# A change to a kernel

A Trainium2 kernel in Tile. Each change is traced through the code before it is run; then its result is given, and at the end why.

## The inputs

From the reference program:

~~~python
D_MODEL = 2048
BATCH = 1
SEQ = 256
DEPTH = 1
DEC_BATCH = 1
DEC_SEQ = 32
PAST_LEN = 256
CHUNK = 64
MIX_WIDTH = D_MODEL
GLA_WIDTH = MIX_WIDTH // 2
FOX_WIDTH = MIX_WIDTH - GLA_WIDTH
GLA_HEADS = 4
GLA_DV = GLA_WIDTH // GLA_HEADS
GLA_DK = GLA_DV // 2
GLA_RANK = 16
GLA_TAU = 16.0
FOX_HD = 128
FOX_HEADS = FOX_WIDTH // FOX_HD
FOX_QBLK = 128
D_FF = 4 * D_MODEL
EPS = 1e-6
PROJ_SIZES = (GLA_HEADS * GLA_DK, GLA_HEADS * GLA_DK, GLA_WIDTH, GLA_RANK, GLA_WIDTH,
              FOX_WIDTH, FOX_WIDTH, FOX_WIDTH, FOX_HEADS)
PROJ_WIDTH = 2 * GLA_HEADS * GLA_DK + 2 * GLA_WIDTH + GLA_RANK + 3 * FOX_WIDTH + FOX_HEADS
kernel_name = "hymba_gla_fox_stream_step"
_drawn_inputs = setup_inputs
def setup_inputs(seed: int = 0) -> dict:
    key = jax.random.key(seed)
    ks = jax.random.split(key, 20)
    def nrm(k, shape, scale=1.0):
        return jax.random.normal(k, shape, jnp.float32) * scale
    def gain(k, shape):
        return 1.0 + 0.05 * jax.random.normal(k, shape, jnp.float32)
    return {
        "x_prompt": nrm(ks[0], (BATCH, SEQ, D_MODEL)),
        "x_sample": nrm(ks[1], (DEC_BATCH, DEC_SEQ, D_MODEL)),
        "cache_fox_k": nrm(ks[2], (DEPTH, DEC_BATCH, PAST_LEN, FOX_HEADS, FOX_HD)),
        "cache_fox_v": nrm(ks[3], (DEPTH, DEC_BATCH, PAST_LEN, FOX_HEADS, FOX_HD)),
        "cache_fox_logf": jax.nn.log_sigmoid(nrm(ks[4], (DEPTH, DEC_BATCH, PAST_LEN, FOX_HEADS)) + 2.0),
        "state_gla": nrm(ks[5], (DEPTH, DEC_BATCH, GLA_HEADS, GLA_DK, GLA_DV), 0.5),
        "g_mix_pre": gain(ks[6], (DEPTH, D_MODEL)),
        "w_in": nrm(ks[7], (DEPTH, D_MODEL, PROJ_WIDTH), D_MODEL ** -0.5),
        "w_gla_gate_up": nrm(ks[8], (DEPTH, GLA_RANK, GLA_HEADS * GLA_DK), GLA_RANK ** -0.5),
        "b_gla_gate": nrm(ks[9], (DEPTH, GLA_HEADS * GLA_DK), 0.1),
        "b_fox_f": nrm(ks[10], (DEPTH, FOX_HEADS), 0.1),
        "g_gla_onorm": gain(ks[11], (DEPTH, GLA_WIDTH)),
        "w_out": nrm(ks[12], (DEPTH, MIX_WIDTH, D_MODEL), MIX_WIDTH ** -0.5),
        "g_mix_post": gain(ks[13], (DEPTH, D_MODEL)),
        "g_mlp_pre": gain(ks[14], (DEPTH, D_MODEL)),
        "w_mlp_up": nrm(ks[15], (DEPTH, D_MODEL, D_FF), D_MODEL ** -0.5),
        "w_mlp_down": nrm(ks[16], (DEPTH, D_FF, D_MODEL), D_FF ** -0.5),
        "g_mlp_post": gain(ks[17], (DEPTH, D_MODEL)),
    }
def setup_inputs(seed=0):
    import zlib
    import numpy as np
    out = dict(_drawn_inputs(seed))
    spreads = {}
    factors = {}
    for name, (base, spread) in spreads.items():
        noise = np.random.default_rng([zlib.crc32(name.encode()), seed]).standard_normal(out[name].shape)
        drawn = base * np.exp(spread * noise) if base else spread * noise
        out[name] = __import__('jax').numpy.asarray(drawn.astype(out[name].dtype))
    for name, factor in factors.items():
        out[name] = (out[name] * factor).astype(out[name].dtype)
    return out
~~~

## The kernel

This version passes the check below. Parts that the changes do not touch are left out, as marked.

~~~python
from collections import deque
from contextlib import ExitStack, nullcontext
import concourse.bass as bass
import concourse.tile as tile
from concourse import bass_utils, mybir
from concourse._compat import with_exitstack
F32 = mybir.dt.float32
F32R = mybir.dt.float32r
I32 = mybir.dt.int32
AF = mybir.ActivationFunctionType
ALU = mybir.AluOpType
AX = mybir.AxisListType
P = 128
D = 2048
KT = D // P
SEQ = 256
DEC = 32
PAST = 256
T = SEQ + DEC
CHUNK = 64
GH, DK, DV = 4, 128, 256
RANK = 16
TAU = 16.0
FH, HD = 8, 128
DFF = 4 * D
EPS = 1e-6
NEG = 1e30
C_QG, C_KG, C_VG, C_LR, C_RG, C_QF, C_KF, C_VF, C_FL = 0, 512, 1024, 2048, 2064, 3088, 4112, 5136, 6160
FL0 = 96
CW = 512
WARM = 8
LEAD = 4
VECTORS = (("pre", 16), ("post", 16), ("mpre", 16), ("mpost", 16), ("on", 8), ("bg", 4))
KP = 2
NO = CW // P
NP = KT // KP
@with_exitstack
def hymba_step(
    ctx: ExitStack,
    tc: tile.TileContext,
    x_prompt, x_sample, x_t, vectors, w_small, b_fox, cache_kt, cache_v, cache_logft, state_gla,
    w_in, w_gate_up, w_out, w_up, w_down,
    y_prompt, y_sample, fk_t, fv_p, fl_t, st_p, fv_s, st_s,
):
    nc = tc.nc
    V, S, G, PE = nc.vector, nc.scalar, nc.gpsimd, nc.tensor
    const = ctx.enter_context(tc.tile_pool(name="const", bufs=1))
    actp = ctx.enter_context(tc.tile_pool(name="actp", bufs=1))
    resp = ctx.enter_context(tc.tile_pool(name="resp", bufs=1))
    wst = ctx.enter_context(tc.tile_pool(name="wst", bufs=4))
    wsp = ctx.enter_context(tc.tile_pool(name="wsp", bufs=4))
    dram = ctx.enter_context(tc.tile_pool(name="dram", bufs=1, space=bass.MemoryType.DRAM))
    ps = ctx.enter_context(tc.tile_pool(name="ps", bufs=4, space=bass.MemoryType.PSUM))
    with tc.high_priority():
        S.preload_act_table_set("natural_log_exp_and_others")
    def soon(offset=400):
        return tc.high_priority(offset=min(offset, tc.cur_priority))
    def accum():
        return ps.tile([P, 512], F32, name="acc", tag="acc", bufs=4)
    def aux():
        return ps.tile([P, 512], F32, name="aux", tag="aux", bufs=4)
    ones = const.tile([P, P], F32, name="ones")
    ones_r = const.tile([P, P], F32R, name="ones_r")
    eps_t = const.tile([P, 1], F32, name="eps_t")
    ident = const.tile([P, P], F32, name="ident")
    with tc.high_priority():
        V.memset(ones, 1.0)
        V.memset(ones_r.bitcast(F32), 1.0)
        V.memset(eps_t, EPS)
# ... lines 70 to 76 left out
    vec = const.tile([P, r0], F32, name="vec")
    def vcol(nm, k):
        return vec[:, rows[nm] + k:rows[nm] + k + 1]
    chunks = []
    low_first = [p for p in range(NP)]
    high_first = low_first[NP // 2:] + low_first[:NP // 2]
    Wi = w_in[0]
    z_order = [("qg", 0, C_QG), ("kg", 0, C_KG), ("vg", 0, C_VG), ("vg", 1, C_VG + CW)]
    for g in range(2):
        z_order += [("qf", g, C_QF + g * CW), ("kf", g, C_KF + g * CW), ("vf", g, C_VF + g * CW)]
    z_order += [("rg", 0, C_RG), ("rg", 1, C_RG + CW)]
    for nm, i, c0 in z_order:
        chunks.append((Wi[:, c0:c0 + CW], high_first if (nm, i) == ("rg", 1) else low_first))
    nz = len(z_order)
    NC = D // CW
    for j in range(NC):
        chunks.append((w_out[0][:, j * CW:(j + 1) * CW], high_first))
    NB = DFF // D
    for b in range(NB):
        for j in range(NC):
            chunks.append((w_up[0][:, b * D + j * CW:b * D + (j + 1) * CW], low_first))
        for j in range(NC):
            chunks.append((w_down[0][b * D:(b + 1) * D, j * CW:(j + 1) * CW], low_first))
    staged, sent, ready, held = {}, {}, {}, {}
    def stage(i):
        if i >= NP * len(chunks) or i in staged:
            return
        src, order = chunks[i // NP]
        k0 = order[i % NP] * KP
        st = wst.tile([P, KP, CW], F32, name="wstage", tag="wstage")
        n = 1 if i == 0 else KP
        with soon() if i >= NP else nullcontext():
            for a in range(0, KP, n):
                sent[i] = nc.sync.dma_start(out=st[:, a:a + n, :], in_=src[(k0 + a) * P:(k0 + a + n) * P, :]
                                            .rearrange("(k p) c -> p k c", p=P))
        staged[i] = st
    def split(i):
        if i >= NP * len(chunks) or i in ready:
            return
        stage(i)
        st = staged[i]
        hi = wsp.tile([P, KP, CW], F32R, name="whi", tag="whi")
        lo = wsp.tile([P, KP, CW], F32R, name="wlo", tag="wlo")
        with ExitStack() as when:
            if i >= NP:
                when.enter_context(soon())
            if i in held:
                for ins in held[i]:
                    when.enter_context(tc.issue_after(ins))
            n = 1 if i == 0 else KP
            for a in range(0, KP, n):
                for ins in held.get((i, a), ()):
                    when.enter_context(tc.issue_after(ins))
                S.copy(out=hi[:, a:a + n, :], in_=st[:, a:a + n, :])
                V.tensor_tensor(out=lo[:, a:a + n, :], in0=st[:, a:a + n, :], in1=hi[:, a:a + n, :].bitcast(F32),
                                op=ALU.subtract)
        ready[i] = hi, lo
    background = deque()
    def tick(n=1):
        for _ in range(n):
            for _ in range(len(background)):
                g = background.popleft()
                r = next(g, None)
                if r is not None:
                    background.append(g)
                if r is not False:
                    break
    def drain():
        while background:
            tick()
    def gemm(ci, a_hi, a_lo, steps=1, ahead=2, own=0, done=None, then={}):
        accs = [accum() for _ in range(NO)]
        def products(p, o):
            hi, lo = ready[ci * NP + p]
            sl, out = slice(o * P, (o + 1) * P), accs[o][:, 0:T]
            for kk in range(KP):
                k = chunks[ci][1][p] * KP + kk
                PE.matmul(out=out, lhsT=hi[:, kk, sl], rhs=a_hi[k], start=(p == 0 and kk == 0), stop=False)
                PE.matmul(out=out, lhsT=hi[:, kk, sl], rhs=a_lo[k], start=False, stop=False)
                PE.matmul(out=out, lhsT=lo[:, kk, sl], rhs=a_hi[k], start=False,
                          stop=(p == NP - 1 and kk == KP - 1))
        for p in range(NP - own):
            i = ci * NP + p
            split(i)
            for n in range(1, ahead + 1):
                stage(i + n + 1)
                if ahead == 2 or p + n < NP + 2:
                    split(i + n)
            for o in range(NO):
                products(p, o)
            if p in then:
                background.append(then[p]())
            tick(steps)
        for p in range(NP - own, NP):
            split(ci * NP + p)
        for o in range(NO if own else 0):
            for p in range(NP - own, NP):
                products(p, o)
            done(o, accs[o])
        return accs
    def act_tiles():
        hi = [actp.tile([P, T], F32R, name=f"ah{k}", tag=f"ah{k}") for k in range(KT)]
        lo = [actp.tile([P, T], F32R, name=f"al{k}", tag=f"al{k}") for k in range(KT)]
        return hi, lo
    def rstd(tile_, ms, n, out):
        v, r, t = tile_(), tile_(), tile_()
        S.activation(out=r, in_=ms, func=AF.Ln, scale=1.0 / n, bias=eps_t)
        V.tensor_scalar(out=v, in0=ms, scalar1=1.0 / n, scalar2=EPS, op0=ALU.mult, op1=ALU.add)
        S.activation(out=r, in_=r, func=AF.Exp, scale=-0.5)
        V.scalar_tensor_tensor(out=t, in0=r, scalar=-0.5, in1=v, op0=ALU.mult, op1=ALU.mult)
        V.tensor_tensor(out=t, in0=t, in1=r, op=ALU.mult)
        V.scalar_tensor_tensor(out=out, in0=t, scalar=1.5, in1=r, op0=ALU.add, op1=ALU.mult)
    def tok_tile():
        return const.tile([P, 3], F32, name="tok", tag="tok", bufs=4)
    def broadcast_tokens(r, out):
        for t in range(3):
            n = P if t < 2 else DEC
            PE.matmul(out=out[:, t * P:t * P + n], lhsT=r[0:n, t:t + 1].broadcast_to([n, P]), rhs=ident[0:n, 0:n],
                      start=True, stop=True)
    def token_sums(pn, parts):
        for i, sq in enumerate(parts):
            last = i == len(parts) - 1
            with ExitStack() as high:
                if not last:
                    high.enter_context(soon())
                PE.matmul(out=pn[:, 0:1], lhsT=sq[:, 0:P], rhs=ones[:, 0:1], start=(i == 0), stop=False)
                for c in range(4):
                    PE.matmul(out=pn[32 * c:32 * c + DEC, 2:3], lhsT=sq[:, SEQ:T], rhs=ones[:, 0:1],
                              start=False, stop=False)
                mm = PE.matmul(out=pn[:, 1:2], lhsT=sq[:, P:SEQ], rhs=ones[:, 0:1], start=False, stop=last)
        return mm
    csc = dram.tile([FH, SEQ + PAST + DEC], F32, name="csc")
    xT2 = [resp.tile([P, 2, T], F32, name=f"xT{k}", tag=f"r{k}") for k in range(KT // 2)]
    xT = [xT2[k // 2][:, k % 2, :] for k in range(KT)]
    rstd0 = const.tile([P, T], F32, name="rstd0")
    with ExitStack() as zc:
        zp = zc.enter_context(tc.tile_pool(name="zp", bufs=1))
        def t288():
            return zp.tile([P, T], F32, name="t288", tag="t288", bufs=13)
        def t384():
            return fox["pool"].tile([P, 384], F32, name="t384", tag="t384", bufs=4)
        h_hi, h_lo = act_tiles()
        xc = ExitStack()
        xin = xc.enter_context(tc.tile_pool(name="xin", bufs=1))
        xs = xin.tile([DEC, D], F32, name="xs")
        xn = [xin.tile([P, 2, CW], F32, name=f"xn{q}") for q in range(4)]
        def x_pair(i):
            nc.sync.dma_start(out=xT2[i], in_=x_t[:, 2 * i:2 * i + 2, :])
        with tc.high_priority():
            S.dma_start(out=xT[0], in_=x_t[:, 0, :])
            S.dma_start(out=vec, in_=vectors)
            stage(0)
            nc.sync.dma_start(out=xT[1], in_=x_t[:, 1, :])
            for i in range(1, 4):
                x_pair(i)
                stage(i)
            x_pair(4)
        ssq = xin.tile([P, 3, 4], F32, name="ssq")
        V.memset(ssq, 0.0)
        junk = xin.tile([P, 512], F32, name="junk", tag="junk")
        def warm_up(n):
            w = aux()
            for _ in range(n):
                PE.matmul(out=w[:, 0:P], lhsT=ones, rhs=ones, start=True, stop=True)
        warm_up(WARM)
        def x_tiles():
            hi = None
            for k in range(KT):
                if k % 2 == 0 and k >= 10:
                    x_pair(k // 2)
                g = vcol("pre", k)
                with tc.issue_after(hi.ins) if k else nullcontext():
                    hi = S.activation(out=h_hi[k], in_=xT[k], func=AF.Copy, scale=g)
                V.scalar_tensor_tensor(out=h_lo[k], in0=xT[k], scalar=g, in1=h_hi[k].bitcast(F32),
                                       op0=ALU.mult, op1=ALU.subtract)
                held[(0, 1) if k == 0 else (k // 2, 0)] = [hi.ins]
                if k == 0:
                    split(0)
                yield True
        def sums():
            for q in range(4):
                cs = slice(q * CW, (q + 1) * CW)
                with tc.issue_after(sent[5 + q].ins):
                    nc.sync.dma_start(out=xn[q], in_=x_prompt[0][:, cs].rearrange("(t p) c -> p t c", p=P))
                    if q == 0:
                        nc.sync.dma_start(out=xs, in_=x_sample[0])
                yield True
            for q in range(4):
                for t in range(2):
                    S.activation(out=junk, in_=xn[q][:, t, :], func=AF.Square, accum_out=ssq[:, t, q:q + 1])
                S.activation(out=junk[0:DEC, :], in_=xs[:, q * CW:(q + 1) * CW], func=AF.Square,
                             accum_out=ssq[0:DEC, 2, q:q + 1])
                yield True
        background.append(x_tiles())
        tick(LEAD)
        def input_norm():
            ms = tok_tile()
            V.tensor_reduce(out=ms, in_=ssq, axis=AX.X, op=ALU.add)
            r = tok_tile()
            rstd(tok_tile, ms, D, r)
            pb = aux()
            broadcast_tokens(r, pb)
            V.tensor_copy(out=rstd0, in_=pb[:, 0:T])
        def evac(acc, scale=1.0):
            z = zp.tile([P, T], F32, name="zt", tag="zt", bufs=22)
            with soon():
                V.scalar_tensor_tensor(out=z, in0=acc[:, 0:T], scalar=scale, in1=rstd0, op0=ALU.mult, op1=ALU.mult)
            return z
        z = {}
        accs = gemm(0, h_hi, h_lo, 2, then={5: sums})
        drain()
        input_norm()
        z["qg", 0] = [evac(a) for a in accs]
        xc.close()
        glc = ExitStack()
        glp = glc.enter_context(tc.tile_pool(name="glp", bufs=1))
        def o_tile(k, name="oT"):
            return zp.tile([P, T], F32, name=f"{name}{k}", tag=f"oT{k}")
        oT = [o_tile(k) for k in range(8)]
        wsm = zp.tile([P, KT, RANK + FH], F32, name="wsm")
        bfx = zp.tile([P, 1], F32, name="bfx")
        cl = zp.tile([P, PAST], F32, name="cl")
        with nc.allow_non_contiguous_dma(reason="narrow columns"), tc.issue_after(sent[NP].ins):
            nc.sync.dma_start(out=wsm, in_=w_small)
            nc.sync.dma_start(out=bfx[FL0:FL0 + FH, :], in_=b_fox.rearrange("o h -> h o"))
            nc.sync.dma_start(out=cl[FL0:FL0 + FH, :], in_=cache_logft)
        pick = zp.tile([P, P], F32, name="pick")
        G.memset(pick, 0.0)
        for at, c0, n in ((0, 0, RANK), (32, 0, RANK), (64, 0, RANK), (FL0, RANK, FH)):
            for q in range(4):
                G.tensor_tensor(out=pick[:, at:at + n], in0=pick[:, at:at + n],
                                in1=ident[:, 32 * q + c0:32 * q + c0 + n], op=ALU.add)
        wgu = glp.tile([P, GH * DK], F32, name="wgu")
        wgr = glp.tile([P, GH * DK], F32R, name="wgr")
        G.memset(wgr.bitcast(F32), 0.0)
        for q in (0, 32, 64):
            S.dma_start(out=wgu[q:q + RANK, :], in_=w_gate_up[0])
            S.copy(out=wgr[q:q + RANK, :], in_=wgu[q:q + RANK, :])
        V.tensor_tensor(out=wgr[32:32 + RANK, :], in0=wgu[32:32 + RANK, :], in1=wgr[32:32 + RANK, :].bitcast(F32),
                        op=ALU.subtract)
        am = glp.tile([P, P], F32, name="am")
        G.memset(am, 1.0)
        G.affine_select(out=am, in_=am, compare_op=ALU.is_ge, fill=0.0, base=0, pattern=[[1, P]],
                        channel_multiplier=-1)
        G.memset(am[0:CHUNK, CHUNK:P], 0.0)
        smask = glp.tile([P, T], F32, name="smask")
        G.memset(smask, 1.0)
        for n in range(5):
            G.memset(smask[:, n * CHUNK:n * CHUNK + 1], 0.0)
        att_t = [glp.tile([P, 3, P], F32, name=f"att{i}") for i in range(GH)]
        ats_t = [glp.tile([DEC, DEC], F32, name=f"ats{i}") for i in range(GH)]
        for i in range(GH):
            G.memset(att_t[i], 0.0)
            G.memset(ats_t[i], 0.0)
        zr = glp.tile([P, T], F32R, name="zr")
        G.memset(zr.bitcast(F32), 0.0)
        def log_sigmoid(out, in_, bias, n0, n1, w, pool_t):
            e, u, l = pool_t(), pool_t(), pool_t()
            sl = (slice(n0, n1), slice(0, w))
            S.activation(out=e[sl], in_=in_, func=AF.Abs, bias=bias)
            S.activation(out=e[sl], in_=e[sl], func=AF.Exp, scale=-1.0)
            V.tensor_scalar(out=u[sl], in0=e[sl], scalar1=1.0, scalar2=None, op0=ALU.add)
            S.activation(out=l[sl], in_=u[sl], func=AF.Ln)
            V.scalar_tensor_tensor(out=u[sl], in0=u[sl], scalar=-1.0, in1=e[sl], op0=ALU.add, op1=ALU.subtract)
            V.tensor_tensor(out=l[sl], in0=l[sl], in1=u[sl], op=ALU.subtract)
            V.tensor_scalar(out=u[sl], in0=in_, scalar1=bias, scalar2=0.0, op0=ALU.add, op1=ALU.min)
            V.tensor_tensor(out=out, in0=u[sl], in1=l[sl], op=ALU.subtract)
        FL = slice(FL0, FL0 + FH)
        lf = zp.tile([P, T], F32, name="lf")
        cc = zp.tile([P, SEQ + PAST + DEC], F32, name="cc")
        cq = zp.tile([P, 2, FH], F32, name="cq")
        cqs = zp.tile([P, 2], F32, name="cqs")
        cS = zp.tile([P, 2, PAST + DEC], F32, name="cS")
        def small_tile():
            wr = wsp.tile([P, KT, 32], F32, name="wr", tag="whi")
            G.memset(wr, 0.0)
            V.tensor_tensor(out=wr[:, :, 0:RANK + FH], in0=wsm,
                            in1=vec[:, 0:KT].unsqueeze(2).broadcast_to([P, KT, RANK + FH]), op=ALU.mult)
            acc = aux()
            for k in range(KT):
                q = 32 * (k % 4)
                PE.matmul(out=acc[q:q + 32, 0:T], lhsT=wr[:, k, :], rhs=xT[k], start=(k < 4), stop=(k >= KT - 4))
            zq = t288()
            V.tensor_tensor(out=zq, in0=acc[:, 0:T], in1=rstd0, op=ALU.mult)
            zs = aux()
            PE.matmul(out=zs[:, 0:T], lhsT=pick, rhs=zq, start=True, stop=True)
            for q in (0, 32):
                S.copy(out=zr[q:q + RANK, :], in_=zs[q:q + RANK, 0:T])
            rs = slice(64, 64 + RANK)
            S.copy(out=zr[rs, :], in_=zs[rs, 0:T])
            V.tensor_tensor(out=zr[rs, :], in0=zs[rs, 0:T], in1=zr[rs, :].bitcast(F32), op=ALU.subtract)
            log_sigmoid(lf[FL, :], zs[FL, 0:T], bfx[FL, :], FL0, FL0 + FH, T, t288)
            G.dma_start(out=fl_t, in_=lf[FL, :])
            on = t288()
            V.memset(on, 1.0)
            V.tensor_tensor_scan(out=cc[FL, 0:SEQ], data0=on[FL, 0:SEQ], data1=lf[FL, 0:SEQ], initial=0.0,
                                 op0=ALU.mult, op1=ALU.add)
            V.tensor_tensor_scan(out=cc[FL, SEQ:SEQ + PAST], data0=on[FL, 0:PAST], data1=cl[FL, 0:PAST],
                                 initial=0.0, op0=ALU.mult, op1=ALU.add)
            V.tensor_tensor_scan(out=cc[FL, SEQ + PAST:], data0=on[FL, 0:DEC], data1=lf[FL, SEQ:T],
                                 initial=cc[FL, SEQ + PAST - 1:SEQ + PAST], op0=ALU.mult, op1=ALU.add)
            G.dma_start(out=csc, in_=cc[FL, :])
            pq = aux()
# ... lines 380 to 382 left out
            for g in range(2):
                for h in range(4):
                    hp = slice(32 * h, 32 * h + DEC)
                    row = csc[4 * g + h:4 * g + h + 1, :]
                    G.dma_start(out=cS[hp, g, :], in_=row[:, SEQ:].broadcast_to([DEC, PAST + DEC]))
                    with nc.allow_non_contiguous_dma(reason="a column"):
                        G.dma_start(out=cqs[hp, g:g + 1], in_=row[:, SEQ + PAST:].rearrange("o q -> q o"))
            for h in range(4):
                hp = slice(32 * h, 32 * h + DEC)
                G.affine_select(out=cS[hp, :, PAST:], in_=cS[hp, :, PAST:], compare_op=ALU.is_ge, fill=NEG, base=0,
                                pattern=[[0, 2], [-1, DEC]], channel_multiplier=1)
        def to_tokens(src, dst):
            pt = aux()
            for t in range(3):
                n = P if t < 2 else DEC
                PE.transpose(out=pt[0:n, t * P:(t + 1) * P], in_=src[:, t * P:t * P + n], identity=ident)
            S.copy(out=dst[:, 0:2, :], in_=pt[:, 0:2 * P].rearrange("p (t c) -> p t c", c=P))
            S.copy(out=dst[0:DEC, 2, :], in_=pt[0:DEC, 2 * P:3 * P])
        def gla_head(h):
            pg = aux()
            PE.matmul(out=pg[:, 0:T], lhsT=wgr[:, h * DK:(h + 1) * DK], rhs=zr, start=True, stop=True)
            qT, kT = z["qg", 0][h], z["kg", 0][h]
            b = t288()
            log_sigmoid(b, pg[:, 0:T], vcol("bg", h), 0, P, T, t288)
            V.tensor_tensor_scan(out=b, data0=smask, data1=b, initial=0.0, op0=ALU.mult, op1=ALU.add)
            e1, e2, e3 = t288(), o_tile(8 + h, "ki"), o_tile(12 + h, "ke")
            bl = b[:, 0:SEQ].rearrange("p (n c) -> p n c", c=CHUNK)
            G.tensor_tensor(out=e3[:, 0:SEQ].rearrange("p (n c) -> p n c", c=CHUNK),
                            in0=bl[:, :, CHUNK - 1:CHUNK].broadcast_to([P, 4, CHUNK]), in1=bl, op=ALU.subtract)
            G.tensor_tensor(out=e3[:, SEQ:T], in0=b[:, T - 1:T].broadcast_to([P, DEC]), in1=b[:, SEQ:T],
                            op=ALU.subtract)
            S.activation(out=e1, in_=b, func=AF.Exp, scale=1.0 / TAU)
            S.activation(out=e2, in_=b, func=AF.Exp, scale=-1.0 / TAU)
            S.activation(out=e3, in_=e3, func=AF.Exp, scale=1.0 / TAU)
            dec = glp.tile([P, 5], F32, name="dec", tag="dec", bufs=GH)
            G.tensor_copy(out=dec[:, 0:4], in_=e1[:, CHUNK - 1:SEQ:CHUNK])
            G.tensor_copy(out=dec[:, 4:5], in_=e1[:, T - 1:T])
            qi, ki, ke = t288(), e2, e3
            V.scalar_tensor_tensor(out=qi, in0=qT, scalar=DK ** -0.5, in1=e1, op0=ALU.mult, op1=ALU.mult)
            V.tensor_tensor(out=ki, in0=kT, in1=e2, op=ALU.mult)
            G.tensor_tensor(out=ke, in0=kT, in1=e3, op=ALU.mult)
            yield True
            c0, c1, c2, c3 = (slice(n * CHUNK, (n + 1) * CHUNK) for n in range(4))
            kd = glp.tile([P, 2 * CHUNK], F32, name="kd", tag="kd", bufs=2)
            kp, q3 = kd[:, 0:CHUNK], kd[:, CHUNK:]
            V.tensor_scalar_mul(out=kp, in0=ke[:, c0], scalar1=dec[:, 1:2])
            V.tensor_scalar_mul(out=q3, in0=qi[:, c3], scalar1=dec[:, 2:3])
            kf = glp.tile([P, T], F32, name="kf", tag="kf", bufs=2)
            G.tensor_tensor(out=dec[:, 2:3], in0=dec[:, 2:3], in1=dec[:, 3:4], op=ALU.mult)
            G.tensor_scalar_mul(out=kf[:, c0], in0=kp, scalar1=dec[:, 2:3])
            G.tensor_scalar_mul(out=kf[:, c1], in0=ke[:, c1], scalar1=dec[:, 2:3])
            G.tensor_scalar_mul(out=kf[:, c2], in0=ke[:, c2], scalar1=dec[:, 3:4])
            G.tensor_copy(out=kf[:, 3 * CHUNK:T], in_=ke[:, 3 * CHUNK:T])
            pa = aux()
            for t in range(3):
                n = P if t < 2 else DEC
                sl = slice(t * P, t * P + n)
                PE.matmul(out=pa[0:n, sl], lhsT=ki[:, sl], rhs=qi[:, sl], start=True, stop=True)
            at, ats = att_t[h], ats_t[h]
            V.copy_predicated(out=at[:, 0:3:2, :], mask=am.bitcast(I32).unsqueeze(1).broadcast_to([P, 2, P]),
                              data=pa[:, 0:SEQ].rearrange("p (t c) -> p t c", c=P))
            V.copy_predicated(out=ats, mask=am[0:DEC, 0:DEC].bitcast(I32), data=pa[0:DEC, SEQ:T])
            px = aux()
            lower, upper = slice(0, CHUNK), slice(CHUNK, P)
            for rows_, cols, keys, queries in (
                (lower, c0, kp, qi[:, c2]), (upper, c0, ke[:, c1], qi[:, c2]),
                (lower, c1, kp, q3), (upper, c1, ke[:, c1], q3),
                (lower, c2, ke[:, c0], qi[:, c1]), (lower, c3, ke[:, c2], qi[:, c3]),
            ):
                PE.matmul(out=px[rows_, cols], lhsT=keys, rhs=queries, start=True, stop=True)
            S.copy(out=at[:, 1, :], in_=px[:, 0:P])
            S.copy(out=at[lower, 0:3:2, upper], in_=px[lower, P:SEQ].rearrange("p (t c) -> p t c", c=CHUNK))
            kN = glp.tile([P, 3, DK], F32, name="kNg", tag="kNg", bufs=GH)
            to_tokens(kf, kN)
            s_in = glp.tile([P, DV], F32, name="s_in", tag="s_in", bufs=GH)
            S.dma_start(out=s_in, in_=state_gla[0, 0, h])
            yield True
            while ("vg", h // 2) not in z:
                yield False
            vN = glp.tile([P, 3, DV], F32, name="vNg", tag="vNg", bufs=2)
            for j in range(2):
                to_tokens(z["vg", h // 2][2 * (h % 2) + j], vN[:, :, j * P:(j + 1) * P])
            yield True
            pk = aux()
            for t in range(2):
                PE.matmul(out=pk[:, 0:DV], lhsT=kN[:, t, :], rhs=vN[:, t, :], start=(t == 0), stop=(t == 1))
            PE.matmul(out=pk[:, DV:], lhsT=kN[0:DEC, 2, :], rhs=vN[0:DEC, 2, :], start=True, stop=True)
            fin = [glp.tile([P, DV], F32, name="gst", tag="gst", bufs=3) for _ in range(2)]
            S.copy(out=fin[0], in_=pk[:, 0:DV])
            V.scalar_tensor_tensor(out=fin[1], in0=s_in, scalar=dec[:, 4:5], in1=pk[:, DV:], op0=ALU.mult, op1=ALU.add)
            G.dma_start(out=st_p[0, 0, h], in_=fin[0])
            G.dma_start(out=st_s[0, 0, h], in_=fin[1])
            yield True
            sq = [t288(), t288()]
            for j in range(2):
                o = aux()
                vs = slice(j * P, (j + 1) * P)
                PE.matmul(out=o[:, 0:SEQ], lhsT=vN[:, 0, vs], rhs=at[:, 0:2, :], start=True, stop=False)
                PE.matmul(out=o[:, P:SEQ], lhsT=vN[:, 1, vs], rhs=at[:, 2, :], start=False, stop=False)
                PE.matmul(out=o[:, SEQ:T], lhsT=vN[0:DEC, 2, vs], rhs=ats, start=False, stop=False)
                PE.matmul(out=o[:, SEQ:T], lhsT=s_in[:, vs], rhs=qi[:, SEQ:T], start=False, stop=True)
                S.activation(out=sq[j], in_=o[:, 0:T], func=AF.Square)
                V.tensor_copy(out=oT[2 * h + j], in_=o[:, 0:T])
            G.tensor_tensor(out=sq[0], in0=sq[0], in1=sq[1], op=ALU.add)
            yield True
            pn = aux()
            hi, lo = (zp.tile([P, T], F32R, name="sqr", tag="t288", bufs=13) for _ in range(2))
            S.copy(out=hi, in_=sq[0])
            V.tensor_tensor(out=lo, in0=sq[0], in1=hi.bitcast(F32), op=ALU.subtract)
            PE.matmul(out=pn[:, 0:T], lhsT=ones_r, rhs=hi, start=True, stop=False)
            PE.matmul(out=pn[:, 0:T], lhsT=ones_r, rhs=lo, start=False, stop=True)
            r = t288()
            rstd(t288, pn[:, 0:T], DV, r)
            for j in range(2):
                k = 2 * h + j
                V.scalar_tensor_tensor(out=oT[k], in0=oT[k], scalar=vcol("on", k), in1=r,
                                       op0=ALU.mult, op1=ALU.mult)
            yield True
        fox = {}
        def fox_group(g):
            hs = slice(4 * g * HD, (4 * g + 4) * HD)
            kc = fox["pool"].tile([P, 4, PAST + DEC], F32, name="kc", tag="kc")
            vc = fox["pool"].tile([P, 2, 4 * HD], F32, name="vc", tag="vc")
            S.dma_start(out=kc[:, :, 0:PAST], in_=cache_kt[4 * g:4 * g + 4].rearrange("h d s -> d h s"))
            S.dma_start(out=vc, in_=cache_v[0, 0].rearrange("(t p) h d -> p t (h d)", p=P)[:, :, hs])
            cP = fox["pool"].tile([P, 4, SEQ], F32, name="cP", tag="cP")
            G.dma_start(out=cP, in_=csc[4 * g:4 * g + 4, 0:SEQ].unsqueeze(0).broadcast_to([P, 4, SEQ]))
            cD = fox["pool"].tile([P, 4, P], F32, name="cD", tag="cD")
# ... lines 511 to 513 left out
            vN = fox["pool"].tile([P, 3, 4 * HD], F32, name="vN", tag="vN")
            fox.update(kc=kc, vc=vc, cP=cP, cD=cD, vN=vN, heads=0)
        def fox_head(g, j):
            h = 4 * g + j
            qT, kT = z["qf", g][j], z["kf", g][j]
            hs = slice(j * HD, (j + 1) * HD)
            vN = fox["vN"][:, :, hs]
            cP, cD = fox["cP"], fox["cD"]
# ... lines 522 to 525 left out
            mx = zp.tile([P, 2], F32, name="mx", tag="mx", bufs=3)
            sm = zp.tile([P, 2], F32, name="sm", tag="sm", bufs=3)
            pT = t384()
            blocks = ((slice(0, P), cD), (slice(P, P + SEQ), cP))
            for i, (bs, ck) in enumerate(blocks):
                V.scalar_tensor_tensor(out=s[:, bs], in0=pa[:, bs], scalar=cq[:, i, h:h + 1], in1=ck[:, j, :],
                                       op0=ALU.add, op1=ALU.subtract)
                V.tensor_reduce(out=mx[:, i:i + 1], in_=s[:, bs], axis=AX.X, op=ALU.max, negate=True)
                S.activation(out=s[:, bs], in_=s[:, bs], func=AF.Exp, bias=mx[:, i:i + 1],
                             accum_out=sm[:, i:i + 1])
            V.reciprocal(out=sm, in_=sm)
            for i, (bs, _) in enumerate(blocks):
                G.tensor_scalar_mul(out=s[:, bs], in0=s[:, bs], scalar1=sm[:, i:i + 1])
            G.dma_start(out=fk_t[h], in_=kT)
            yield True
            pp = aux()
            for i in range(3):
                PE.transpose(out=pp[:, i * P:(i + 1) * P], in_=s[:, i * P:(i + 1) * P], identity=ident)
            V.tensor_copy(out=pT, in_=pp[:, 0:384])
            yield True
            while ("vf", g) not in z:
                yield False
            to_tokens(z["vf", g][j], vN)
            fox["heads"] += 1
            yield True
            po = aux()
            PE.matmul(out=po[:, 0:SEQ], lhsT=vN[:, 0, :], rhs=pT[:, 0:SEQ], start=True, stop=False)
            PE.matmul(out=po[:, P:SEQ], lhsT=vN[:, 1, :], rhs=pT[:, SEQ:384], start=False, stop=True)
            S.copy(out=oT[8 + h][:, 0:SEQ], in_=po[:, 0:SEQ])
            yield True
        def fox_sample(g):
            keys = fox["kc"]
            for j in range(4):
                S.copy(out=keys[:, j, PAST:], in_=z["kf", g][j][:, SEQ:T])
                yield True
            ps_ = aux()
            for j in range(4):
                PE.matmul(out=ps_[32 * j:32 * j + DEC, 0:T], lhsT=z["qf", g][j][:, SEQ:T], rhs=keys[:, j, :],
                          start=True, stop=True)
            s = t288()
            mx = zp.tile([P, 1], F32, name="mxs", tag="mxs", bufs=2)
            sm = zp.tile([P, 1], F32, name="sms", tag="sms", bufs=2)
            V.scalar_tensor_tensor(out=s, in0=ps_[:, 0:T], scalar=cqs[:, g:g + 1], in1=cS[:, g, :],
                                   op0=ALU.add, op1=ALU.subtract)
            V.tensor_reduce(out=mx, in_=s, axis=AX.X, op=ALU.max, negate=True)
            S.activation(out=s, in_=s, func=AF.Exp, bias=mx, accum_out=sm)
            V.reciprocal(out=sm, in_=sm)
            V.tensor_scalar_mul(out=s, in0=s, scalar1=sm)
            yield True
            pp = aux()
            for t in range(3):
                n = P if t < 2 else DEC
                PE.transpose(out=pp[0:n, t * P:(t + 1) * P], in_=s[:, t * P:t * P + n], identity=ident)
            pT = t384()
            V.tensor_copy(out=pT[:, 0:2 * P], in_=pp[:, 0:2 * P])
            V.tensor_copy(out=pT[0:DEC, 2 * P:384], in_=pp[0:DEC, 2 * P:384])
            yield True
            while fox["heads"] < 4:
                yield False
            po = aux()
            for t in range(3):
                for j in range(4):
                    hs = slice(j * HD, (j + 1) * HD)
                    os_ = slice(32 * j, 32 * j + DEC)
                    rows_, values = (slice(0, P), fox["vc"][:, t, hs]) if t < 2 else (slice(0, DEC), fox["vN"][0:DEC, 2, hs])
                    PE.matmul(out=po[os_, 0:HD], lhsT=pT[rows_, t * P + 32 * j:t * P + 32 * j + DEC], rhs=values,
                              start=(t == 0), stop=(t == 2))
            oN = t288()
            S.copy(out=oN[:, 0:HD], in_=po[:, 0:HD])
            PE.transpose(out=po[:, HD:2 * HD], in_=oN[:, 0:HD], identity=ident)
            for j in range(4):
                S.copy(out=oT[8 + 4 * g + j][:, SEQ:T], in_=po[:, HD + 32 * j:HD + 32 * j + DEC])
            hd = slice(4 * g, 4 * g + 4)
            src = fox["vN"]
            for t in range(2):
                G.dma_start(out=fv_p[0, 0, t * P:(t + 1) * P, hd, :],
                            in_=src[:, t, :].rearrange("p (h d) -> p h d", d=HD))
            G.dma_start(out=fv_s[0, 0, :, hd, :], in_=src[0:DEC, 2, :].rearrange("p (h d) -> p h d", d=HD))
            yield True
        def out_gate(k, acc):
            r = evac(acc)
            e = t288()
            S.activation(out=e, in_=r, func=AF.Exp, scale=-1.0)
            V.tensor_scalar(out=e, in0=e, scalar1=1.0, scalar2=None, op0=ALU.add)
            V.reciprocal(out=e, in_=e)
            G.tensor_tensor(out=r, in0=r, in1=oT[k], op=ALU.mult)
            V.tensor_tensor(out=oT[k], in0=r, in1=e, op=ALU.mult)
        rgs = []
        for ci in range(1, nz):
# ... lines 615 to 620 left out
            if nm == "rg" and i == 1:
                drain()
            accs = gemm(ci, h_hi, h_lo, 2 if ci >= nz - 2 else 1)
            if nm == "rg":
                rgs.append(accs)
                if i == 0:
                    for o in range(NO):
                        out_gate(o, accs[o])
                continue
            z[nm, i] = [evac(a, HD ** -0.5 if nm == "qf" else 1.0) for a in accs]
            if nm == "kg":
                small_tile()
                background.extend(gla_head(h) for h in range(GH))
            if nm == "kf" and i == 0:
                drain()
                glc.close()
                oT += [o_tile(k) for k in range(8, KT)]
                fox["pool"] = zc.enter_context(tc.tile_pool(name="fxp", bufs=1))
        o_hi, o_lo = act_tiles()
        def split_o(ks):
            for k in ks:
                S.copy(out=o_hi[k], in_=oT[k])
                V.tensor_tensor(out=o_lo[k], in0=oT[k], in1=o_hi[k].bitcast(F32), op=ALU.subtract)
        split_o(list(range(8, KT)) + list(range(NO)))
        for o in range(NO):
            out_gate(NO + o, rgs[1][o])
            split_o([NO + o])
    mp = ctx.enter_context(tc.tile_pool(name="mp", bufs=1))
    def tmp():
        return mp.tile([P, T], F32, name="tmp", tag="tmp", bufs=8)
    def add_square(total, src, first):
        if first:
            S.activation(out=total, in_=src, func=AF.Square)
        else:
            q = tmp()
            S.activation(out=q, in_=src, func=AF.Square)
            G.tensor_tensor(out=total, in0=total, in1=q, op=ALU.add)
    def square(src):
        q = tmp()
        S.activation(out=q, in_=src, func=AF.Square)
        return q
    xN = [mp.tile([P, w], F32, name=f"xN{t}", tag=f"n{t}") for t, w in enumerate((D, D, D // 4))]
    yN = [mp.tile([P, w], F32, name=f"yN{t}") for t, w in enumerate((D, D, D // 4))]
    for t in range(2):
        G.dma_start(out=xN[t], in_=x_prompt[0, t * P:(t + 1) * P, :])
    def by_tile(src, o):
        return src.rearrange("t (j o c) -> o t j c", o=NO, c=P)[o]
    for o in range(NO):
        G.dma_start(out=xN[2][32 * o:32 * o + DEC, :].rearrange("t (j c) -> t j c", c=P), in_=by_tile(x_sample[0], o))
    yT = [mp.tile([P, T], F32, name=f"yT{k}", tag=f"y{k}") for k in range(KT)]
    sac1 = mp.tile([P, T], F32, name="sac1", tag="sac", bufs=2)
    last = []
    for j in range(NC):
        accs = gemm(nz + j, o_hi, o_lo, ahead=2 if j < NC - 1 else 3)
# ... lines 675 to 690 left out
        V.tensor_scalar_mul(out=yT[k], in0=accs[o][:, 0:T], scalar1=vcol("post", k))
# ... lines 692 to 695 left out
    def turn(c, t, py):
        for o in range(NO):
            PE.transpose(out=py[:, o * P:(o + 1) * P], in_=yT[NO * c + o][:, t * P:(t + 1) * P], identity=ident)
# ... lines 699 to 701 left out
        py = accum() if i < NO else aux()
# ... lines 703 to 709 left out
    sac2 = mp.tile([P, T], F32, name="sac2", tag="sac", bufs=2)
    order = {}
    turned = None
    def mlp_input(k):
        nonlocal turned
        y = mp.tile([P, T], F32, name=f"y{k}", tag=f"uh{k}")
# ... lines 716 to 731 left out
    def mlp_inputs():
        for k in range(4, KT, 2):
            mlp_input(k)
            mlp_input(k + 1)
            for n in range(k - 4, k - 2):
                add_square(sac2, ys[n], n == 0)
            yield True
        for n in range(KT - 4, KT):
            add_square(sac2, ys[n], n == 0)
        yield True
# ... lines 742 to 748 left out
    r2 = mp.tile([P, T], F32, name="r2")
    def mlp_norm():
        pn = aux()
        PE.matmul(out=pn[:, 0:T], lhsT=ones, rhs=sac2, start=True, stop=True)
        rstd(tmp, pn[:, 0:T], D, r2)
# ... lines 754 to 765 left out
        py = aux()
# ... lines 767 to 771 left out
        V.scalar_tensor_tensor(out=yN[2], in0=py, scalar=rt1[:, 2:3], in1=xN[2], op0=ALU.mult, op1=ALU.add)
# ... lines 773 to 775 left out
    for b in range(NB):
        u_hi = [mp.tile([P, T], F32R, name=f"uh{k}", tag=f"uh{k}") for k in range(KT)]
        ul2 = [resp.tile([P, 2, T], F32R, name=f"ul{k}", tag=f"r{k}") for k in range(KT // 2)]
        u_lo = [ul2[k // 2][:, k % 2, :] for k in range(KT)]
        for j in range(NC):
# ... lines 781 to 785 left out
            for o in range(NO):
                k = NO * j + o
                t = mp.tile([P, T], F32, name="ev", tag="ev", bufs=4)
# ... lines 789 to 798 left out
        if b == 0:
            dT = [mp.tile([P, T], F32, name=f"dT{k}", tag=f"y{k}") for k in range(KT)]
        if b == NB - 1:
            sac3 = mp.tile([P, T], F32, name="sac3", tag="sac", bufs=2)
            dN = [mp.tile([P, D], F32, name=f"dN{t}", tag=f"n{t}") for t in range(2)]
            psm = aux()
            last = []
        def take(k, acc):
            if b == 0:
                V.tensor_copy(out=dT[k], in_=acc[:, 0:T])
            else:
                V.tensor_tensor(out=dT[k], in0=acc[:, 0:T], in1=dT[k], op=ALU.add)
# ... lines 811 to 816 left out
    def gained(k):
        dg = tmp()
        V.tensor_scalar_mul(out=dg, in0=dT[k], scalar1=vcol("mpost", k))
        return dg
    def turn_out(j, dgs, pd, tiles):
        for o in tiles:
            for t in range(2):
                turn = PE.transpose(out=pd[t][:, o * P:(o + 1) * P], in_=dgs[o][:, t * P:(t + 1) * P], identity=ident)
        return turn
    def turn_sample(j, dgs, behind):
        with tc.issue_after(behind.ins):
            for o in range(NO):
                PE.matmul(out=psm[32 * o:32 * o + DEC, j * P:(j + 1) * P], lhsT=dgs[o][:, SEQ:T], rhs=ident,
                          start=True, stop=True)
    for j in range(NC - 1):
        accs = gemm(ci, u_hi, u_lo)
# ... lines 833 to 842 left out
    def last_tile(o, acc):
        k = KT - NO + o
        take(k, acc)
        q = square(dT[k])
        if o < NO - 1:
            V.tensor_tensor(out=sac3, in0=sac3, in1=q, op=ALU.add)
        else:
            last.append(q)
        dgs.append(gained(k))
        if 0 < o < NO - 1:
            turn_out(NC - 1, dgs, pd, [o - 1])
    gemm(ci, u_hi, u_lo, own=4, done=last_tile)
# ... lines 855 to 861 left out
    def finish(eng, t, src, c):
        r = rt3[:, t:t + 1]
        y = yN[t][:, c * CW:(c + 1) * CW]
        if eng is V:
            V.scalar_tensor_tensor(out=y, in0=src, scalar=r, in1=y, op0=ALU.mult, op1=ALU.add)
        else:
            S.activation(out=src, in_=src, func=AF.Copy, scale=r)
            G.tensor_tensor(out=y, in0=src, in1=y, op=ALU.add)
    def store(t, c, n):
        cs = slice(c * CW, (c + n) * CW)
        nc.sync.dma_start(out=y_prompt[0, t * P:(t + 1) * P, cs], in_=yN[t][:, cs])
    def dcol(t, c):
        return dN[t][:, c * CW:(c + 1) * CW]
# ... lines 875 to 887 left out
        S.dma_start(out=by_tile(y_sample[0], o), in_=yN[2][32 * o:32 * o + DEC, :].rearrange("t (j c) -> t j c", c=P))
# ... lines 889 to 893 left out
    def tiles(a):
        return a.reshape(KT, P, -1).transpose(1, 0, 2)
# ... lines 896 to 911 left out
_OUTS = [(1, SEQ, D), (1, DEC, D), (FH, HD, T), (1, 1, SEQ, FH, HD), (FH, T), (1, 1, GH, DK, DV),
         (1, 1, DEC, FH, HD), (1, 1, GH, DK, DV)]
def kernel(**inputs):
# ... lines 915 to 920 left out
    for name, a in laid_out({n: _np.asarray(a) for n, a in inputs.items()}).items():
        a = _np.ascontiguousarray(a)
        arrays[f"in_{name}_dram"] = a
        args.append(nc.dram_tensor(f"in_{name}_dram", a.shape, mybir.dt.from_np(a.dtype), kind="ExternalInput").ap())
    for i, shape in enumerate(_OUTS):
        args.append(nc.dram_tensor(f"out_{i}_dram", shape, F32, kind="ExternalOutput").ap())
# ... lines 927 to 933 left out
~~~

## The check

Each version is built for the chip and then run in the instruction-level simulator with its race detector on. The run must end, and the outputs must be finite and agree with the reference within bounds. A version can fail by a data race, a semaphore race, a deadlock, NaN or inf, wrong values, a read of memory that it has not written, or a refusal by the build. The simulator fills memory that was never written with NaN and refuses most reads of bytes that still belong to an earlier tile. Tile gives a tile its slot at its first write; tiles of one tag take their slots in the order in which the code first writes them, while other ready work may be reordered; a deadlock over slots is found when the kernel is built.

## Change 1, to the kernel above

~~~diff
--- before.py
+++ after.py
@@ -216,24 +216,17 @@
         def t384():
             return fox["pool"].tile([P, 384], F32, name="t384", tag="t384", bufs=4)
         h_hi, h_lo = act_tiles()
-        xc = ExitStack()
-        xin = xc.enter_context(tc.tile_pool(name="xin", bufs=1))
-        xs = xin.tile([DEC, D], F32, name="xs")
-        xn = [xin.tile([P, 2, CW], F32, name=f"xn{q}") for q in range(4)]
         def x_pair(i):
             nc.sync.dma_start(out=xT2[i], in_=x_t[:, 2 * i:2 * i + 2, :])
         with tc.high_priority():
+            S.dma_start(out=vec, in_=vectors)
             S.dma_start(out=xT[0], in_=x_t[:, 0, :])
-            S.dma_start(out=vec, in_=vectors)
             stage(0)
             nc.sync.dma_start(out=xT[1], in_=x_t[:, 1, :])
             for i in range(1, 4):
                 x_pair(i)
                 stage(i)
             x_pair(4)
-        ssq = xin.tile([P, 3, 4], F32, name="ssq")
-        V.memset(ssq, 0.0)
-        junk = xin.tile([P, 512], F32, name="junk", tag="junk")
         def warm_up(n):
             w = aux()
             for _ in range(n):
@@ -253,41 +246,31 @@
                 if k == 0:
                     split(0)
                 yield True
+        ssq = t288()
         def sums():
-            for q in range(4):
-                cs = slice(q * CW, (q + 1) * CW)
-                with tc.issue_after(sent[5 + q].ins):
-                    nc.sync.dma_start(out=xn[q], in_=x_prompt[0][:, cs].rearrange("(t p) c -> p t c", p=P))
-                    if q == 0:
-                        nc.sync.dma_start(out=xs, in_=x_sample[0])
-                yield True
-            for q in range(4):
-                for t in range(2):
-                    S.activation(out=junk, in_=xn[q][:, t, :], func=AF.Square, accum_out=ssq[:, t, q:q + 1])
-                S.activation(out=junk[0:DEC, :], in_=xs[:, q * CW:(q + 1) * CW], func=AF.Square,
-                             accum_out=ssq[0:DEC, 2, q:q + 1])
-                yield True
+            for k in range(KT):
+                q = t288() if k else ssq
+                S.activation(out=q, in_=xT[k], func=AF.Square)
+                if k:
+                    G.tensor_tensor(out=ssq, in0=ssq, in1=q, op=ALU.add)
+                if k % 4 == 3:
+                    yield True
         background.append(x_tiles())
         tick(LEAD)
         def input_norm():
-            ms = tok_tile()
-            V.tensor_reduce(out=ms, in_=ssq, axis=AX.X, op=ALU.add)
-            r = tok_tile()
-            rstd(tok_tile, ms, D, r)
             pb = aux()
-            broadcast_tokens(r, pb)
-            V.tensor_copy(out=rstd0, in_=pb[:, 0:T])
+            PE.matmul(out=pb[:, 0:T], lhsT=ones, rhs=ssq, start=True, stop=True)
+            rstd(t288, pb[:, 0:T], D, rstd0)
         def evac(acc, scale=1.0):
             z = zp.tile([P, T], F32, name="zt", tag="zt", bufs=22)
             with soon():
                 V.scalar_tensor_tensor(out=z, in0=acc[:, 0:T], scalar=scale, in1=rstd0, op0=ALU.mult, op1=ALU.mult)
             return z
         z = {}
-        accs = gemm(0, h_hi, h_lo, 2, then={5: sums})
+        accs = gemm(0, h_hi, h_lo, 2, then={4: sums})
         drain()
         input_norm()
         z["qg", 0] = [evac(a) for a in accs]
-        xc.close()
         glc = ExitStack()
         glp = glc.enter_context(tc.tile_pool(name="glp", bufs=1))
         def o_tile(k, name="oT"):
~~~

### Trace

1. The hunks in order.
 - The `xin` pool with `xs` and `xn` goes. The `vec` DMA moves ahead of the `xT[0]` DMA on the ScalarE queue. `ssq` `[P,3,4]`, its memset and `junk` go.
 - `ssq = t288()` takes a `[P, T]` tile of `zp`, tag `t288`, 13 slots.
 - `sums()` no longer loads and squares token-major copies. It squares `xT[0..15]`, adds them into `ssq` on GpSimd, and yields after k = 3, 7, 11, 15: four yields instead of eight.
 - `input_norm` becomes a ones-matmul into one `aux()` bank and `rstd(t288, pb[:, 0:T], D, rstd0)`.
 - `then={5: sums}` becomes `then={4: sums}`. `xc.close()` goes.

2. DMA reorder. `vec` and `xT[0]` are different tiles and both are written before `x_tiles` reads them. Either order of issue leaves the reads dependent on their own DMA, so this closes.

3. Removed block. What goes with it is the issue-order edges of `tc.issue_after(sent[5 + q].ins)` on the `xn` and `xs` loads, the memset of `ssq`, and the release of the pool at `xc.close()`. In the printed lines, nothing after the hunk names `xs`, `xn`, `junk` or `xin`. The loads that carried those edges are gone as well.

4. First write of the new `ssq`. At k = 0, `q = t288() if k else ssq` makes `q` the tile `ssq` itself, and `S.activation(out=q, in_=xT[k], func=AF.Square)` writes all 128 x 288 elements. At k = 1 a new tile is squared and `G.tensor_tensor(out=ssq, in0=ssq, in1=q, op=ALU.add)` accumulates. The last trip, k = 15, does the same. No memset is needed. All operands are SBUF, so GpSimd is legal.

5. Slots of `t288`. Does the ring fill? `ssq` holds one of 13 until the matmul in `input_norm`. The other 15 tiles each live from one square to one add, which waits on nothing later than itself, so twelve slots recycle. `rstd` then takes three. The adds do not depend on those three, so no cycle forms.

6. Operands of `input_norm`. `pb[:, 0:T]` is 288 fp32, 1152 bytes, inside one 2 KiB bank. With `lhsT=ones` every output row holds the sum over the 128 partitions, which is the mean-square numerator for each token, already broadcast. In `rstd`, `S.activation(out=r, in_=ms, ...)` reads PSUM on ScalarE, and the `V.tensor_scalar` reads one PSUM input. The last instruction writes `rstd0` `[P, T]`, the shape that `evac` reads. The sum over k of squares over partitions covers all 2048 features, so the arithmetic is right.

7. The changed start of `sums`. `tick` must be followed by hand, because `x_tiles` feeds `h_hi` and `h_lo` from the same queue. One pass of the outer loop in `tick` runs `g = background.popleft()`, `r = next(g, None)`, appends `g` at the back, and breaks when `r is not False`. Both generators yield `True`, so each tick advances exactly one generator, and two generators alternate.

8. Ticks before the new entry. `x_tiles` yields once for each k.
 - `tick(LEAD)` with `LEAD = 4`: k = 0, 1, 2, 3.
 - `gemm(0, h_hi, h_lo, 2, ...)` calls `tick(2)` after the products of each p. p = 0: k = 4, 5. p = 1: 6, 7. p = 2: 8, 9. p = 3: 10, 11.

9. Ticks from p = 4. `if p in then: background.append(then[p]())` precedes `tick(steps)`, so the queue is `[x_tiles, sums]`.
 - p = 4: first tick, `x_tiles` k = 12; second tick, `sums` k = 0..3.
 - p = 5: `x_tiles` k = 13; `sums` 4..7.
 - p = 6: `x_tiles` k = 14; `sums` 8..11.
 - p = 7: only after its products, `x_tiles` k = 15; `sums` 12..15.

10. What the products of each p need. Chunk 0 is `("qg", 0, ...)`, whose order is `low_first`, so `k = chunks[ci][1][p] * KP + kk` gives k = 2p and 2p + 1.
 - p = 5 reads 10 and 11, written at p = 3.
 - p = 6 reads 12 and 13, written at the ends of p = 4 and p = 5.
 - p = 7 reads 14, written at the end of p = 6, and 15.
 Is `h_hi[15]` written anywhere before the products of p = 7? Its only writer is `hi = S.activation(out=h_hi[k], in_=xT[k], ...)` in trip k = 15 of `x_tiles`, which runs in the tick after those products. `h_lo[15]` is in the same position, by the `V.scalar_tensor_tensor` of that trip.

11. Could another line advance `x_tiles` earlier? `split` and `stage` do not touch `background`. `own=0` here, and `drain()` follows the gemm. No extra tick exists.

12. Check of the count against the earlier version, which passes. With `then={5: sums}`, p = 4 runs k = 12 and 13, p = 5 runs 14 and one trip of `sums`, and p = 6 runs 15. Every tile was then written before p = 7, with nothing to spare. Starting one p earlier takes one more tick from `x_tiles` and delays k = 15 past its reader.

13. Consequence. `PE.matmul(out=out, lhsT=hi[:, kk, sl], rhs=a_hi[k], ...)` with k = 15 is traced while `actp` tile `ah15` has had no write. Dependencies follow the trace order: no earlier writer exists for the matmul to wait on, and the later activation is a write after a read. `act_tiles()` is called here for the first time, so no earlier generation of tag `ah15` holds data either. The matmul for `lo[:, kk, sl]` and the one with `a_lo[15]` have the same fault, for all four o. Every schedule meets it.

14. Remaining places. `sums` at p = 7 reads `xT[14]` and `xT[15]`; `x_pair(7)` is traced at k = 14, at the end of p = 6, so those reads have a writer. `xT[12]` and `xT[13]` come from `x_pair(6)` at the end of p = 4. The `held` entries for pairs may be absent when `split` runs, and `held.get((i, a), ())` accepts that; they are only ordering edges. These close.

15. Weighing. The new sum of squares, its tile ring and the norm hold up. The certain fault is the read of `h_hi[15]` and `h_lo[15]` in the last step of the first gemm, before their first write. The forecast is a refusal or report of a read of memory never written. NaN in the accumulators would be the later symptom of the same read, and a build stop over a tile without a slot is a less likely form. The left-out lines do not bear on this.

Verdict before the run: it reads memory that it has not written, or goes out of bounds (chance of passing: 3 in 100).

### Result

The version read memory that it had not written, or went out of bounds.

~~~text
RuntimeError: Attempt to read data for sbuf tensor ah15_116 (id: 35) accessed memory that's uninitialized
~~~

## Trying a fix

Steps 9 to 13 found this fault. The tensor `ah15_116` is the `actp` tile with tag `ah15`, which is `h_hi[15]`. The p = 7 products of the first gemm read it one tick before `x_tiles` writes it, because `then={4: sums}` takes a tick too early.

~~~diff
--- before.py
+++ after.py
@@ -268,5 +268,5 @@
             return z
         z = {}
-        accs = gemm(0, h_hi, h_lo, 2, then={4: sums})
+        accs = gemm(0, h_hi, h_lo, 2, then={5: sums})
         drain()
         input_norm()
~~~

With `sums` queued at p = 5, `x_tiles` runs k = 12 and 13 at p = 4, 14 at p = 5 and 15 at p = 6, before the products of p = 7. `sums` makes three of its four trips in the gemm and the last in `drain()`, ahead of `input_norm`. The new `ssq` holds one of 13 `t288` slots, with no cycle. The remaining risk is a fault in a later part that the first read hid, which looks small. Chance of passing: 93 in 100.

The patched version passed the check.

The run confirms that every read of the first gemm now has its write traced before it; it was not made on a chip. The patch cures the fault without a manual ordering edge: the writes of k = 15 are now traced first, so Tile itself makes the p = 7 matmuls wait for them. It gives up only the earlier start of `sums`, one p later than in change 1. `LEAD = 5` with `then={4: sums}` would also bring k = 15 to p = 6, but was not run.

## Why change 1 failed

The deciding rule is that under Tile a read takes its read-after-write order only from writers already traced; it follows from the code and the message. Before the change, `then={5: sums}` left `x_tiles` alone in the queue through p = 4, so trip k = 15 was traced at p = 6, before its readers.

A run on a chip would be wrong too: nothing orders the write of k = 15 before these matmuls, so they would multiply stale SBUF bytes (not run).

The trace in hindsight. The forecast was right, by the real cause. Steps 8 to 11 decided it, and recounted they hold, as does step 12. The result settles the weighing in step 15: the read itself was reported, rather than NaN or a build stop. The new sum of squares, its `t288` ring and the norm, cleared in steps 4 to 6, stand unchanged in the patched version.

To carry over. When a change moves the tick at which a second generator joins a round-robin queue, recount by hand which trip of the first generator runs before each consumer, above all the last one.
